# A change to a kernel

A Trainium2 kernel in Tile. Each change is traced through the code before it is run; then its result is given, and at the end why.

## The inputs

From the reference program:

~~~python
D_MODEL = 1024
BATCH = 1
SEQ = 1024
DEPTH = 2
HEAD_DIM = 64
N_HEADS = D_MODEL // HEAD_DIM
N_KV_HEADS = 4
GROUP = N_HEADS // N_KV_HEADS
HQ = N_HEADS * HEAD_DIM
HKV = N_KV_HEADS * HEAD_DIM
N_A_LAYERS = DEPTH // 2
N_B_LAYERS = DEPTH - N_A_LAYERS
SWA_WINDOW = 128
Q_BLOCK = 128
N_BRANCH = 3
CMP_LEN = 32
CMP_STRIDE = 16
CMP_HIDDEN = 256
SEL_BLOCK = 64
SEL_TOP = 8
SEL_FORCE_LOCAL = 2
SEL_CHUNK = 32
NSA_WINDOW = 512
NUM_BUCKETS = 32
MAX_DISTANCE = 128
EPS = 1e-6
NEG = -1e30
FORCE_BONUS = 1e6
A_IN = 2 * HQ + 2 * HKV
B_IN = HQ + N_BRANCH * N_HEADS + N_BRANCH * HQ
kernel_name = "yoco_swa_sink_nsa_hybrid"
_drawn_inputs = setup_inputs
def setup_inputs(seed: int = 0) -> dict:
    key = jax.random.key(seed)
    ks = jax.random.split(key, 24)
    f32 = jnp.float32
    nrm = lambda k, shape, s: jax.random.normal(k, shape, f32) * s
    return {
        "x": nrm(ks[0], (BATCH, SEQ, D_MODEL), 1.0),
        "rel_table": nrm(ks[1], (NUM_BUCKETS, N_HEADS), 0.5),
        "a_norm": 1.0 + nrm(ks[2], (N_A_LAYERS, D_MODEL), 0.02),
        "a_w_in": nrm(ks[3], (N_A_LAYERS, D_MODEL, A_IN), D_MODEL ** -0.5),
        "a_q_gain": 1.0 + nrm(ks[4], (N_A_LAYERS, HEAD_DIM), 0.02),
        "a_k_gain": 1.0 + nrm(ks[5], (N_A_LAYERS, HEAD_DIM), 0.02),
        "a_sink": nrm(ks[6], (N_A_LAYERS, N_HEADS), 1.0),
        "a_w_out": nrm(ks[7], (N_A_LAYERS, HQ, D_MODEL), HQ ** -0.5),
        "kv_norm": 1.0 + nrm(ks[8], (D_MODEL,), 0.02),
        "kv_w": nrm(ks[9], (D_MODEL, 2 * N_BRANCH * HKV), D_MODEL ** -0.5),
        "kv_k_gain": 1.0 + nrm(ks[10], (N_BRANCH, HEAD_DIM), 0.02),
        "cmp_k_pos": nrm(ks[11], (CMP_LEN, HEAD_DIM), 0.1),
        "cmp_k_w1": nrm(ks[12], (CMP_LEN * HEAD_DIM, CMP_HIDDEN), (CMP_LEN * HEAD_DIM) ** -0.5),
        "cmp_k_w2": nrm(ks[13], (CMP_HIDDEN, HEAD_DIM), CMP_HIDDEN ** -0.5),
        "cmp_v_pos": nrm(ks[14], (CMP_LEN, HEAD_DIM), 0.1),
        "cmp_v_w1": nrm(ks[15], (CMP_LEN * HEAD_DIM, CMP_HIDDEN), (CMP_LEN * HEAD_DIM) ** -0.5),
        "cmp_v_w2": nrm(ks[16], (CMP_HIDDEN, HEAD_DIM), CMP_HIDDEN ** -0.5),
        "b_norm": 1.0 + nrm(ks[17], (N_B_LAYERS, D_MODEL), 0.02),
        "b_w_in": nrm(ks[18], (N_B_LAYERS, D_MODEL, B_IN), D_MODEL ** -0.5),
        "b_q_gain": 1.0 + nrm(ks[19], (N_B_LAYERS, HEAD_DIM), 0.02),
        "b_w_out": nrm(ks[20], (N_B_LAYERS, HQ, D_MODEL), HQ ** -0.5),
    }
def setup_inputs(seed=0):
    import zlib
    import numpy as np
    out = dict(_drawn_inputs(seed))
    spreads = {}
    factors = {'a_norm': 8.0,
     'a_q_gain': 8.0,
     'a_k_gain': 8.0,
     'a_sink': 7.599,
     'kv_norm': 8.0,
     'kv_k_gain': 8.0,
     'cmp_k_pos': 8.0,
     'cmp_v_pos': 13.44,
     'b_norm': 8.0,
     'b_q_gain': 8.0}
    for name, (base, spread) in spreads.items():
        noise = np.random.default_rng([zlib.crc32(name.encode()), seed]).standard_normal(out[name].shape)
        drawn = base * np.exp(spread * noise) if base else spread * noise
        out[name] = __import__('jax').numpy.asarray(drawn.astype(out[name].dtype))
    for name, factor in factors.items():
        out[name] = (out[name] * factor).astype(out[name].dtype)
    return out
~~~

## The kernel

This version passes the check below. Parts that the changes do not touch are left out, as marked.

~~~python
import math
from contextlib import ExitStack
import numpy as np
import concourse.bass as bass
import concourse.tile as tile
from concourse import mybir
from concourse._compat import with_exitstack
F32 = mybir.dt.float32
F32R = mybir.dt.float32r
I32 = mybir.dt.int32
AF = mybir.ActivationFunctionType
ALU = mybir.AluOpType
# ... lines 13 to 17 left out
D = 1024
NT = S // P
KC = D // P
NH = 16
# ... lines 22 to 31 left out
SLOT = 1024
KEYS = (0, 2), (2, 4), (4, NT)
def _bcast(ap, n, axis):
    shape = list(ap.shape)
# ... lines 36 to 44 left out
class Plan:
# ... lines 46 to 51 left out
    def buf(self, ring):
        self.made[ring] = k = self.made.get(ring, -1) + 1
        return {"ring": ring, "left": 0, "at": 0.0, "k": k}
    def op(self, eng, cost, fn, after=(), new=(), use=(), prio=0.0, lat=0.2, shy=0.0, behind=(), held=0.0):
        engs = eng if isinstance(eng, dict) else {eng: cost}
        o = {"engs": engs, "fn": fn, "after": [x for x in after if x], "new": list(new), "prio": prio, "lat": lat, "shy": shy, "held": held}
        o["behind"] = [x for x in behind if x]
        o["bufs"] = list(new) + list(use)
        o["n"] = len(self.ops)
        for b in o["bufs"]:
            b["left"] += 1
        self.ops.append(o)
        return o
    def run(self):
        nxt = {}
        for o in self.ops:
            o["wait"] = len(o["after"]) + len(o["behind"])
            o["at"] = 0.0
            for x in o["after"]:
# ... lines 71 to 77 left out
        while ready:
            best = None
            for o in ready:
                at = o["at"]
                count = {}
                for b in o["new"]:
# ... lines 84 to 89 left out
                    if k >= 0:
                        old = taken[r][k]
                        at = max(at, old["at"]) if not old["left"] else None
                        if at is None:
                            break
                if at is None:
# ... lines 96 to 98 left out
                if best is None or key < best[0]:
# ... lines 100 to 108 left out
            if o["held"]:
                free["DMA"] = max(start + 1.1, free.get("DMA", 0.0)) + o["held"]
# ... lines 111 to 122 left out
class Trunk:
    def __init__(self, ctx, tc, a):
# ... lines 125 to 127 left out
        self.turn, self.lasting, self.ready = 0, 1, []
# ... lines 129 to 131 left out
    def dense_psum(self):
        self.banks = {"mm": 6, "tp": 2}
        return self.psum("dense")
    def attention_psum(self):
        self.banks = {"mm": 3, "tp": 2, "ob": 2, "op": 1}
# ... lines 137 to 141 left out
    def bank(self, tag, name):
        pool = self.turns if tag == "tp" else self.ps
# ... lines 144 to 146 left out
    def tp(self, name):
        return self.bank("tp", name)
# ... lines 149 to 173 left out
    def plan_rsqrt(self, get, n, scale, name, c, after, new, use, prio):
        for k, step in enumerate(self.rsqrt_steps(get, n, scale, name, c)):
            after = [self.plan.op("DVE", 0.19, step, after, [] if k else new, use + (new if k else []), prio, 0.02)]
        return after[0]
# ... lines 178 to 182 left out
    def split(self, hi, lo, src, scale=None, low=None):
        nc = self.nc
        if scale is None:
            nc.scalar.copy(hi, src)
            (low or nc.vector).tensor_tensor(lo, src, hi.bitcast(F32), op=ALU.subtract)
# ... lines 188 to 192 left out
    def slot(self, name):
        k = self.turn % (self.wslots * self.lasting + self.wmore)
        self.turn += 1
        if k < self.wslots * self.lasting:
            return self.wp.tile([P, 2, SLOT], F32R, tag="w", name=name, bufs=self.wslots)
        return self.wx.tile([P, 2, SLOT], F32R, tag="wx", name=name, bufs=self.wmore)
    def load_w(self, w, c0, n, name, gain=None, rows=D):
        kk = SLOT // n
        slots = []
        for k0 in range(0, rows // P, kk):
            m = min(kk, rows // P - k0)
            sl = self.slot(f"w_{name}_{k0}")
            stg = self.wp.tile([P, SLOT], F32, tag="stage", name=f"ws_{name}_{k0}", bufs=self.stages)[:, : m * n]
            self.load_part(stg, w, c0, n, k0, m)
            if gain is None:
                self.split(sl[:, 0, : m * n], sl[:, 1, : m * n], stg)
            else:
                for k in range(m):
                    cols = slice(k * n, (k + 1) * n)
                    self.split(sl[:, 0, cols], sl[:, 1, cols], stg[:, cols], gain[:, k0 + k : k0 + k + 1])
            slots.append(sl)
        def get(z, k):
            return slots[k // kk][:, z, (k % kk) * n : (k % kk + 1) * n]
        return get
    def load_part(self, stg, w, c0, n, k0, m):
        r = k0 * P
# ... lines 219 to 225 stand in the diff
        for j, k0 in enumerate(range(0, rows // P, kk)):
            m = min(kk, rows // P - k0)
            c = {}
            slots.append(c)
            place = stage(j) if stage else None
            sb = plan.buf("stage") if place is None else None
            mine = own if j == 0 else None
            wb = None if mine else plan.buf("w")
            stgs, ws = ([b] if b else [] for b in (sb, wb))
            def load(c=c, place=place, k0=k0, m=m):
                if place is None:
                    place = self.wp.tile([P, SLOT], F32, tag="stage", name=f"ws_{name}_{k0}", bufs=self.stages)
                c["s"] = place[:, : m * n]
                self.load_part(c["s"], w, c0, n, k0, m)
            def high(c=c, k0=k0, m=m, mine=mine):
                sl = None if mine else self.slot(f"w_{name}_{k0}")
                c["w"] = mine() if mine else [sl[:, z] for z in (0, 1)]
                if gain is None:
                    nc.scalar.copy(c["w"][0][:, : m * n], c["s"])
                    return
                for k in range(m):
                    cols = slice(k * n, (k + 1) * n)
                    nc.scalar.activation(c["w"][0][:, cols], c["s"][:, cols], AF.Copy, scale=gain()[:, k0 + k : k0 + k + 1])
            def low(c=c, k0=k0, m=m):
                hi, lo = c["w"]
                if gain is None:
                    nc.vector.tensor_tensor(lo[:, : m * n], c["s"], hi[:, : m * n].bitcast(F32), op=ALU.subtract)
                    return
                for k in range(m):
                    cols = slice(k * n, (k + 1) * n)
                    nc.vector.scalar_tensor_tensor(
# ... lines 257 to 266 stand in the diff
            return slots[k // kk]["w"][z][:, (k % kk) * n : (k % kk + 1) * n]
        return get, made, bufs
    def proj_tok(self, ps, xt, i, w):
        h, o = divmod(i, 4)
        mm = self.nc.tensor.matmul
        for k in range(KC):
            xh, xl = (xt[h][:, z, k, o * P : (o + 1) * P] for z in (0, 1))
            mm(ps, xh, w(0, k), start=(k == 0), stop=False)
            mm(ps, xh, w(1, k), start=False, stop=False)
            mm(ps, xl, w(0, k), start=False, stop=(k == KC - 1))
    def plan_proj(self, c, xt, i, weights, xops, name, prio, parted=False, first=()):
        plan = self.plan
        w, made, bufs = weights
# ... lines 280 to 297 left out
        for n, (k, ys) in enumerate(order):
            need = [made[k][0] if 0 in ys else None, made[k][1] if 1 in ys else None]
            a = plan.op(
                "PE", 0.227 * (2 * (0 in ys) + (1 in ys)), run(k, ys, n == 0, n == len(order) - 1),
                [a] + need + xops[k // 4] + (list(first) if n == 0 else []), [] if n else [mb],
# ... lines 303 to 306 left out
    def plan_norm(self, c, j, x, after, xt, i, name, prio, gain=None, xbuf=()):
        nc, plan = self.nc, self.plan
        h, o = divmod(i, 4)
        def scale():
            y = c["y"][:, j : j + 1]
            if gain is not None:
                nc.vector.scalar_tensor_tensor(x(), x(), y, gain(), op0=ALU.mult, op1=ALU.mult)
# ... lines 314 to 316 left out
        a = plan.op("DVE", 1.31 if gain else 0.72, scale, after, [], ([chain] if chain else []) + list(xbuf), prio)
        out = []
        for k in (0, 4):
            u = {}
            tb = plan.buf("tp")
            def turn(k=k, u=u):
                u["t"] = self.tp(f"xt_{name}_{i}_{k}")
                for m in range(4):
                    nc.tensor.transpose(u["t"][:, m * P : (m + 1) * P], x()[:, (k + m) * P : (k + m + 1) * P], self.ident)
            def part(z, k=k):
                return xt[h][:, z, k : k + 4, o * P : (o + 1) * P]
            def high(u=u, part=part):
                nc.scalar.copy(part(0), u["t"].rearrange("p (j c) -> p j c", j=4))
            def low(u=u, part=part):
                nc.vector.tensor_tensor(
                    part(1), u["t"].rearrange("p (j c) -> p j c", j=4), part(0).bitcast(F32), op=ALU.subtract
                )
            t = plan.op("PE", 0.66, turn, [a], [tb], list(xbuf), prio + 0.1 * k)
            b = plan.op("ACT", 0.57, high, [t], [], [tb], prio + 0.1 * k)
            b = plan.op("DVE", 0.66, low, [b], [], [tb], prio + 0.1 * k)
# ... lines 337 to 351 left out
    def constants(self):
        nc, a, sm = self.nc, self.a, self.small
        dma = nc.gpsimd.dma_start
        c = self.table
        self.ident = c[:, :P]
        self.tri = c[:, P : 2 * P]
        self.force = c[:, 2 * P : 2 * P + 64].rearrange("p (t j) -> p t j", t=4)
        self.valid0 = c[:, 2 * P + 64 : 2 * P + 65]
        self.rows = r = sm.tile([22, P], F32, name="rows")
        for k, src in ((0, a["kv_norm"]), (KC, a["b_norm"][0])):
            dma(r[k : k + KC, :], src.rearrange("(k p) -> k p", p=P))
        for k, src in ((16, a["a_k_gain"]), (17, a["a_q_gain"]), (18, a["b_q_gain"]), (19, a["kv_k_gain"])):
            n = src.shape[0]
            dma(r[k : k + n, :].rearrange("n (z d) -> n z d", z=2), _bcast(src, 2, 1))
    def gains(self):
        nc = self.nc
        cols = self.small.tile([P, 22], F32, name="cols")
        t = self.tp("cols")
        nc.tensor.transpose(t[:, :22], self.rows, self.ident[:22, :22])
        nc.vector.tensor_copy(cols, t[:, :22])
        nc.vector.tensor_scalar(cols[:, 17:19], cols[:, 17:19], 0.125, None, op0=ALU.mult)
        self.gkv, self.gb = cols[:, :KC], cols[:, KC : 2 * KC]
        self.ak, self.aq, self.bq, *self.kg = (cols[:, k : k + 1] for k in range(16, 22))
    def bias_vectors(self, tmp):
        nc, a = self.nc, self.a
        dma = nc.gpsimd.dma_start
        tb = tmp.tile([32, NH], F32, name="tb", bufs=1)
        dma(tb, a["rel_table"])
        oh = tmp.tile([P, D], F32, tag="xn", name="oh", bufs=2)[:32, :VW]
        dma(oh, a["onehot"])
        sk = tmp.tile([P, 2, NH], F32, name="sk", bufs=1)
        dma(sk[:, 0, :], a["a_sink"][0].partition_broadcast(P))
        dma(sk[:, 1, :], a["rel_table"][31].partition_broadcast(P))
        pv = self.mm("pvec")
        nc.tensor.matmul(pv[:NH, :], tb, oh, start=True, stop=True)
        both = tmp.tile([P, D], F32, tag="xn", name="vecs", bufs=2)[:NH]
# ... lines 388 to 419 left out
    def turned(self, pool, qn, gain, tag, name):
        nc = self.nc
        n = qn.shape[1]
        t = self.tp(f"{tag}t_{name}")
        for j in range(0, n, P):
            nc.tensor.transpose(t[:, j : j + P], qn[:, j : j + P], self.ident)
        qs = pool.tile([P, 2, 512], F32R, tag="qs", name=f"{tag}s_{name}", bufs=2)
        self.split(qs[:, 0, :n], qs[:, 1, :n], t[:, :n], gain)
# ... lines 428 to 434 left out
    def plan_keys(self, pool, cs, bufs, ready, kd, gain, m, name, prio, gop=None):
        nc, plan = self.nc, self.plan
# ... lines 437 to 453 left out
        def turn():
            c["t"] = t = self.tp(f"kt_{nm}")
            for k in range(4):
                i, j = k % 2, k // 2
                nc.tensor.transpose(t[:, k * P : (k + 1) * P], c["n"][:, i * 256 + j * P : i * 256 + (j + 1) * P], self.ident)
        def high():
            c["ks"] = pool.tile([P, 2, 512], F32R, tag="qs", name=f"ks_{nm}", bufs=2)
            nc.scalar.activation(c["ks"][:, 0], c["t"], AF.Copy, scale=gain())
        def low():
            nc.vector.scalar_tensor_tensor(
                c["ks"][:, 1], c["t"], gain(), c["ks"][:, 0].bitcast(F32), op0=ALU.mult, op1=ALU.subtract
# ... lines 465 to 469 left out
        tb = plan.buf("tp")
# ... lines 471 to 476 left out
        a = plan.op("PE", 0.66, turn, [a], [tb], [nb], prio)
        a = plan.op("ACT", 0.57, high, [a, gop], [qb], [tb], prio)
        a = plan.op("DVE", 0.68, low, [a], [], [tb, qb], prio)
        plan.op("SP", 0.5, store, [a], [], [qb], prio, 2.2, held=1.46)
# ... lines 481 to 484 left out
    def query_chunk(self, pool, xt, w_in, cs, qd, name, gain, qgain, gates=None, w=None):
        nc = self.nc
        nq = 256 * len(cs)
        n = nq if gates is None else nq + 48
        w = w or self.load_w(w_in, cs[0] * 256, n, f"{name}{cs[0]}", gain)
        def unit(i):
            s = {}
            nm = f"{name}_{cs[0]}_{i}"
            def proj():
# ... lines 494 to 497 left out
                if gates is not None:
# ... lines 499 to 504 left out
            def turn():
                qs = self.turned(pool, s["n"], qgain, "q", nm)
                for k, c in enumerate(cs):
                    for z in range(2):
                        nc.sync.dma_start(
                            qd[c, i, :, :, z].rearrange("y d n -> d y n"),
                            qs[z * HD : (z + 1) * HD, :, k * 256 : (k + 1) * 256].bitcast(F32),
                        )
            return [[proj], [norm], [turn]]
# ... lines 514 to 532 left out
    def preload(self, w_in, firsts, gain):
        self.turn, self.lasting, more, self.wmore = 0, 1, self.wmore, 0
        self.ready = [self.load_w(w_in, c0, 256, f"pre{c0}", gain) for c0 in firsts]
        self.wmore = more
    def plan_z(self, pool, xt, w_in, c0, gain, uds, prio, nm):
        nc, plan = self.nc, self.plan
        mm = nc.tensor.matmul
        ws, cs, ends = [], [{}, {}], []
        wbs = [plan.buf("w") for _ in range(2)]
        have = self.ready.pop(0) if self.ready else None
        if have:
            ws = [plan.op("SP", 0.0, lambda: None, [], [wb], [], -99.0, 0.0) for wb in wbs]
        for q in range(0 if have else 2):
            ws.append(self.plan_split(
                lambda q=q: w_in[q * 512 : (q + 1) * 512, c0 : c0 + 256].rearrange("(k p) n -> p k n", p=P), 4,
                self.w_slot(cs[q], f"{nm}{q}"), [], [wbs[q]], [], prio, f"{nm}{q}",
                gain=None if gain is None else gain[:, 4 * q : 4 * q + 4],
            ))
        for z in range(2):
            bank = "mm" if have and z and self.zmm else "op"
            ob, tb = plan.buf(bank), plan.buf("zt")
# ... lines 554 to 570 left out
            for k in range(KC):
                a = plan.op(
                    "PE", 0.66, product(k), [a, ws[k // 4]], [] if k else [ob], [wbs[k // 4]] + ([ob] if k else []), prio,
# ... lines 574 to 576 left out
            a = plan.op("ACT", 0.5, tanh, [a], [tb], [ob], prio)
            a = plan.op("DVE", 0.61, join, [a], [], [tb, ob], prio)
            ends.append(plan.op("SP", 0.5, store, [a], [], [tb], prio, 2.2, held=0.73))
        return pe, ends
    def plan_split(self, src, kk, get, after, new, use, prio, nm, lat=3.5, gain=None):
        nc, plan = self.nc, self.plan
        sb = plan.buf("stage")
        c = {}
        def load():
            c["s"] = self.tile(self.wp, "stage", [P, SLOT], f"ws_{nm}")
            nc.sync.dma_start(c["s"].rearrange("p (k n) -> p k n", k=kk), src())
        a = plan.op("SP", 0.6, load, after, [sb], [], prio, lat, held=1.46)
        return self.plan_parts(lambda: c["s"], sb, get, [a], new, use, prio, gain, kk)
    def plan_parts(self, src, sb, get, after, new, use, prio, gain=None, kk=1):
        nc, plan = self.nc, self.plan
        def high():
            if gain is None:
                nc.scalar.copy(get()[:, 0], src())
                return
            n = SLOT // kk
            for k in range(kk):
                cols = slice(k * n, (k + 1) * n)
                nc.scalar.activation(get()[:, 0, cols], src()[:, cols], AF.Copy, scale=gain[:, k : k + 1])
        def low(e):
            w = get()
            self.engine(e).tensor_tensor(w[:, 1], src(), w[:, 0].bitcast(F32), op=ALU.subtract)
        def low_gain():
            n = SLOT // kk
            w = get()
            for k in range(kk):
                cols = slice(k * n, (k + 1) * n)
                nc.vector.scalar_tensor_tensor(
                    w[:, 1, cols], src()[:, cols], gain[:, k : k + 1], w[:, 0, cols].bitcast(F32),
                    op0=ALU.mult, op1=ALU.subtract,
                )
        a = plan.op("ACT", 0.95 if gain is None else 0.21 * kk + 0.8, high, after, new, [sb] + use, prio)
        if gain is not None:
            return plan.op("DVE", 0.14 * kk + 1.03, low_gain, [a], [], [sb] + new + use, prio)
        return plan.op({"DVE": 1.17, "POOL": 2.2}, 0, low, [a], [], [sb] + new + use, prio)
    def w_slot(self, c, nm):
        def get():
            if "w" not in c:
                c["w"] = self.tile(self.wp, "w", [P, 2, SLOT], f"w_{nm}", F32R)
            return c["w"]
        return get
    def plan_out(self, pool, w, gd, x, out, gops, pes, place, prio, rank, rms=None):
        nc, plan = self.nc, self.plan
        mm = nc.tensor.matmul
        c = {}
        slots = [[None] * 4 for _ in range(2)]
        sops = [[None] * 4 for _ in range(2)]
        wbufs = []
        def switch():
            c["w"] = place.tile([P, 4, 2, SLOT], F32R, tag="xt", name="wo", bufs=1)
        def weights(half, q, after):
# ... lines 632 to 636 left out
            sops[half][q] = self.plan_split(
                lambda: w[q * 256 : (q + 1) * 256, half * 512 : (half + 1) * 512].rearrange("(k p) n -> p k n", p=P),
                2, s["get"], after, new, [], prio if half else prio + self.wolate, f"wo{half}_{q}",
            )
        a = plan.op("SP", 0.0, switch, pes, [], [], prio, 0.0)
# ... lines 642 to 645 left out
        def tile(i, gops):
# ... lines 647 to 649 left out
            def rows():
                if "g" not in t:
                    t["g"] = self.tile(pool, "gs", [P, 2, SLOT], f"gs_{i}", F32R)
                return t["g"]
            if isinstance(gd, list):
                lo = self.plan_parts(lambda: gd[i]["g"], gd[i]["buf"], rows, gops, [gb], [], p)
            else:
                lo = self.plan_split(lambda: gd[i], KC, rows, gops, [gb], [], p, f"g{i}", 2.8)
# ... lines 658 to 663 left out
            for half in (1, 0):
                bank = "mm" if i == NT - 1 else self.obanks[half]
                xb, ob = plan.buf("xo"), plan.buf(bank)
                cols = slice(half * 512, (half + 1) * 512)
# ... lines 668 to 680 left out
                def load_x(cols=cols, half=half, u=u):
                    u["x"] = self.tile(pool, "xo", [P, 512], f"xo_{i}_{half}")
                    nc.sync.dma_start(u["x"], x(i)[:, cols])
                def add(u=u):
                    nc.vector.tensor_tensor(u["x"], u["ps"], u["x"], op=ALU.add)
                def store(cols=cols, u=u):
                    nc.sync.dma_start(out(i)[:, cols], u["x"])
# ... lines 688 to 692 left out
                xl = plan.op("SP", 0.5, load_x, gops, [xb], [], p, 2.5, held=0.73)
                a = lo
                for k in range(KC):
                    use = [gb] + ([ob] if k else []) + ([wbufs[k // 2]] if half else [])
                    a = plan.op("PE", 0.66, product(k), [a, sops[half][k // 2]], [] if k else [ob], use, p, shy=self.shy)
                a = plan.op("DVE", 0.61, add, [a, xl], [], [ob, xb], p)
                plan.op("SP", 0.5, store, [a], [], [xb], p, 2.2, held=0.73)
                if rms is not None:
                    sq.append(plan.op("ACT", 0.65, square, [a], [], [xb], p))
            if rms is not None:
                for step in [rsum] + self.rsqrt_steps(lambda: t["sum"], 1, 1.0 / D, f"o{i}", t) + [rput]:
# ... lines 704 to 706 left out
    def plan_query(self, pool, src, prio, ub, nm, pair=None):
        nc, plan = self.nc, self.plan
        c = {}
        def load():
            if pair is None:
                q = self.tile(pool, "qt", [P, 512], f"q_{nm}")
            else:
                if "t" not in pair:
                    pair["t"] = self.xr.tile([P, D], F32, tag="xr", name=f"q_{nm}", bufs=2)
# ... lines 716 to 723 left out
        if pair is None:
            qb = plan.buf("qt")
            return get, qb, plan.op("SP", 0.6, load, [], [qb, ub], [], prio, 2.3, held=0.73)
        if "op" not in pair:
            pair["buf"] = qb = plan.buf("xr")
            pair["op"] = op = plan.op("SP", 0.6, load, [], [qb, ub], [], prio, 2.3, held=0.73)
        else:
            qb = pair["buf"]
            op = plan.op("SP", 0.6, load, [], [ub], [qb], prio, 2.3, held=0.73, behind=[pair["op"]])
        return get, qb, op
    def plan_pv(self, pool, p, pb, v, vuse, o, ob, blocks, after, first, prio, nm, turned=None):
        nc, plan = self.nc, self.plan
# ... lines 736 to 740 left out
        for j in range(n):
            tb = plan.buf("tp")
            c = {}
            cols = slice(j * P, (j + 1) * P)
            def turn(j=j, c=c, cols=cols):
                c["t"] = t = self.tp(f"pt_{nm}_{j}")
                for g in range(GRP):
                    nc.tensor.transpose(t[:, g * P : (g + 1) * P], p()[:, g, cols], self.ident)
            def out(e, c=c, cols=cols):
                t = c["t"].rearrange("p (g c) -> p g c", g=GRP)
                nc.scalar.copy(p()[:, :, cols], t) if e == "ACT" else nc.vector.tensor_copy(p()[:, :, cols], t)
# ... lines 752 to 758 left out
            mine = [ob] if j == 0 and first is None else []
            turned = plan.op("PE", 0.43, turn, after, [tb] + mine, [pb], prio, behind=[turned])
            outs.append(plan.op({"ACT": 0.48, "DVE": 0.6}, 0, out, [turned], [], [tb, pb], prio))
            if (j + 1) * runs // n > j * runs // n:
                js = list(range(done, j + 1))
                done = j + 1
                last = plan.op(
                    "PE", 0.15 + 0.45 * len(js), lambda js=js, times=times: times(js), outs + [last], [], [pb, ob] + vuse, prio
# ... lines 767 to 769 left out
    def plan_spread(self, pool, get, rows, rd, u, ubuf, scale, after, prio, nm):
        nc, plan = self.nc, self.plan
        tb, rb, bb = plan.buf("tp"), plan.buf("rr"), plan.buf("rb")
        c = {}
        def turn():
            c["t"] = self.tp(f"rt_{nm}")
            nc.tensor.transpose(c["t"][:rows, :P], get(), self.ident)
        def out():
            c["r"] = self.tile(pool, "rr", [8, P], f"rr_{nm}")
            nc.scalar.activation(c["r"][:rows], c["t"][:rows, :P], AF.Copy, scale=scale)
        def store():
            nc.sync.dma_start(rd, c["r"][:rows])
        def load():
            c["b"] = b = self.tile(pool, "rb", [P, rows // 2, P], f"rb_{nm}")
            for z in range(2):
                src = bass.AP(
                    tensor=rd.tensor, offset=rd.offset + z * P, ap=[[0, HD], [2 * P, rows // 2], [1, P]]
# ... lines 787 to 790 left out
        a = plan.op("PE", 0.11, turn, after, [tb], [], prio)
        a = plan.op("ACT", 0.16, out, [a], [rb], [tb], prio)
        a = plan.op("SP", 0.5, store, [a], [], [rb], prio, 2.2)
        a = plan.op("SP", 1.0, load, [a], [bb], [], prio, 2.2, held=0.09 * rows)
        return plan.op("POOL", 0.16 * rows, times, [a] + ubuf[1:], [], [bb, ubuf[0]], prio)
# ... lines 796 to 799 left out
    def layer_a(self):
        nc, tc, a = self.nc, self.tc, self.a
        w_in = a["a_w_in"][0]
# ... lines 803 to 806 left out
        kv = tc.tile_pool(name="akv", bufs=1, side="right")
# ... lines 808 to 814 left out
        with ExitStack() as es:
# ... lines 816 to 820 left out
            p1 = first.enter_context(tc.tile_pool(name="a1", bufs=2, side="right", reuse_waits="tile"))
            dd = [tables.tile([P, GRP, 2 * P], F32, name=f"dd_a{h}") for h in range(NKV)]
            places = [t.rearrange("p g w -> p (g w)") for t in dd]
            gain = p1.tile([P, D], F32, name="gain", bufs=1)
            self.plan = plan = Plan(
                dict(self.banks, w=7, stage=self.stages, xr=2, kraw=2, sq=1, qn=2, qs=2, chain=3), ("mm", "tp")
            )
            with tc.manual_schedule():
# ... lines 829 to 835 left out
                def ident():
# ... lines 837 to 845 left out
                def gain_copy(z):
                    return lambda: nc.scalar.copy(gain[:, z * 512 : (z + 1) * 512], gc[z])
                xs, loads = {}, {}
                def plan_load(i, prio):
                    xb = plan.buf("xr") if i in (0, 1, 6, 7) else None
                    def load():
                        if xb:
                            xs[i] = self.xr.tile([P, D], F32, tag="xr", name=f"x_{i}", bufs=2)
                        elif i < 4:
                            xs[i] = p1.tile([P, D], F32, tag="xn", name=f"x_{i}", bufs=2)
                        else:
                            xs[i] = places[i - 4]
# ... lines 858 to 864 stand in the diff
                    gb = plan.buf("mm")
# ... lines 866 to 872 stand in the diff
                    plan_load(i, 10.0 * i - 80)
                waq = self.plan_weights(w_in, 0, 512, "aq0", 55.0)
                xops = {}
                for tiles in ((0,), (1,), (2, 3), (4, 5), (6, 7)):
                    i0 = tiles[0]
                    cb = plan.buf("chain")
                    c = {"buf": cb}
                    prio = 10.0 * i0 - 22
                    def square(j, i, c=c, n=len(tiles), i0=i0):
                        def run():
                            if j == 0:
                                c["ss"] = self.st.tile([P, n], F32, tag="ss", name=f"ss_a{i0}")
                            junk = p1.tile([P, D], mybir.dt.bfloat16, tag="jk", name=f"jk_a{i}", bufs=1)
# ... lines 886 to 888 left out
                    for j, i in enumerate(tiles):
                        op, xb = loads[i]
                        sq.append(plan.op("ACT", 1.25, square(j, i), [op] + sq, [] if j else [cb], xb + ([cb] if j else []), prio))
                    y = self.plan_rsqrt(lambda c=c: c["ss"], len(tiles), 1.0 / D, f"a{i0}", c, sq, [], [cb], prio)
                    for j, i in enumerate(tiles):
                        xops[i] = self.plan_norm(
                            c, j, lambda i=i: xs[i], [y, iop] + gops, xt, i, "a", 10.0 * i - 15, lambda: gain, loads[i][1]
                        )
                cs, pbufs, ends = [], [], []
                for i in range(NT):
                    c = {}
                    steps, mb = self.plan_proj(c, xt, i, wkv, xops[i], f"akv_{i}", 10.0 * i, parted=i < 2)
                    cs.append(c)
                    pbufs.append(mb)
                    ends.append(steps[-1])
                    def values(i=i, c=c):
                        nc.scalar.copy(v[:, :, i, :], c["ps"][:, 256:].rearrange("p (h d) -> p h d", d=HD))
                    plan.op("ACT", 0.36, values, [ends[i]], [], [mb], 10.0 * i + 5)
                    if i == 1:
                        gop = plan.op("PE", 0.15, self.gains, [ends[0], iop], [], [], 5.0)
                    if i % 2:
                        self.plan_keys(
                            p1, cs[i - 1 :], pbufs[i - 1 :], ends[i - 1 :], kd, lambda: self.ak, i // 2, "a", 10.0 * i + 5, gop
                        )
                plan.run()
            waq = waq[0]
            self.bias_vectors(p1)
            for cs in ((0, 1), (2, 3)):
                pipeline(self.query_chunk(p1, xt, w_in, cs, qd, "aq", None, self.aq, w=None if cs[0] else waq))
                for h in cs:
                    t = dd[h]
                    nc.sync.dma_start(t, self.bias[h * GRP : (h + 1) * GRP].rearrange("g p w -> p g w"))
                    nc.vector.tensor_tensor(t[:, :, :P], t[:, :, :P], _bcast(self.tri, GRP, 1), op=ALU.add)
            first.close()
            kp = left.enter_context(tc.tile_pool(name="keys", bufs=1))
            ks = [kp.tile([P, 2, S], F32R, name=f"k_a{h}") for h in range(NKV)]
            for c in range(4):
                if c == 1:
                    self.preload(w_in, [1536 + (self.zfirst + k) * 256 for k in range(2)], None)
                    self.turn = self.lasting = 0
                w = self.load_w(w_in, 1536 + c * 256, 256, f"az{c}")
# ... lines 930 to 940 left out
        with tc.tile_pool(name="a2", bufs=2, reuse_waits="tile") as p2:
            self.plan_a(p2, xt, qd, uz, rd, v, list(zip(ks, dd)), x1, lambda i: x_in[i], out)
# ... lines 943 to 945 left out
    def plan_a(self, pool, xt, qd, uzd, rd, v, quads, x1, x, out):
        nc, a = self.nc, self.a
        self.plan = plan = Plan(dict(
            self.banks, w=self.wslots, unit=8, uz=5, qt=4, p=4, rr=3, rb=2, xr=2, zt=2, gs=2, xo=3, stage=self.stages,
        ), ("mm", "tp"))
# ... lines 951 to 958 left out
        for i in range(NT):
            for h in range(NKV):
                after = zs.get(h, []) if i >= 4 else []
                gops[i].append(self.plan_unit_a(pool, i, h, qd[h, i], uzd[h, i], rd[h, i], gsrc[i], v, quads[h], after))
# ... lines 963 to 966 left out
        plan.shun = {"DVE": self.shun}
        with self.tc.manual_schedule():
            plan.run()
    def plan_unit_a(self, pool, i, h, qd, uzd, rd, gsrc, v, quad, after):
        nc, plan, st = self.nc, self.plan, pool
        nm = f"a{i}_{h}"
        prio = 4.0 * i + h
# ... lines 974 to 1024 left out
        def close():
            if "g" not in gsrc:
                gsrc["g"] = self.xr.tile([P, D], F32, tag="xr", name=f"g_{nm}", bufs=2)
# ... lines 1028 to 1030 left out
        for j in range(2):
            mb = plan.buf("mm")
            a = first = plan.op("PE", n / 600.0, scores(j), [qop], [mb] + ([] if j else [pb]), [qb], prio, behind=[first])
# ... lines 1034 to 1039 left out
        ld = plan.op("SP", 0.5, load_u, [qop] + after, [zb], [], prio, 2.2, held=0.36)
        tm = self.plan_spread(pool, lambda: c["r"], GRP, rd, lambda: c["uz"], [zb, ld], 0.5, [r], prio, nm)
        o, _ = self.plan_pv(
            pool, lambda: c["p"], pb, lambda: v[:, h], [], out, ob, list(range(b0, i + 1)), es[:GRP], None, prio, nm
# ... lines 1044 to 1051 left out
    def plan_compress(self, pool, w1, w2, pos, e, tokens, name, prio):
        nc, plan = self.nc, self.plan
        mm = nc.tensor.matmul
        c = {"us": [], "ph": {}}
        def load():
# ... lines 1057 to 1060 left out
        def turn():
            c["t"] = t = self.tp(f"pos_{name}")
            nc.tensor.transpose(t[:, :16], c["pos"], self.ident[:16, :16])
        def clear():
            nc.vector.memset(e()[:, :, :, 256:].bitcast(F32), 0.0)
        def part(z):
# ... lines 1067 to 1069 left out
        def high():
            nc.scalar.copy(part(0), src())
        def low():
            nc.vector.tensor_tensor(part(1), src(), part(0).bitcast(F32), op=ALU.subtract)
# ... lines 1074 to 1086 left out
        ld = plan.op("SP", 1.0, load, [], [], [], prio - 40, 2.5, held=0.3)
        tb = plan.buf("tp")
        a = plan.op("PE", 0.1, turn, [ld], [tb], [], prio - 30)
        z = plan.op("DVE", 0.17, clear, [tokens[0]], [], [], prio - 30)
        a = plan.op("ACT", 0.2, high, [a, z], [], [tb], prio - 30)
        a = plan.op("DVE", 0.2, low, [a], [], [tb], prio - 30)
        w, made, bufs = self.plan_weights(w1, 0, 256, f"{name}w", prio - 20, rows=2048)
        pb = [plan.buf("mm") for _ in range(2)]
        after = [a] + tokens
        for k in range(16):
            a = plan.op("PE", 0.74, product(k), after + list(made[k]), [] if k else pb, bufs[k] + (pb if k else []), prio)
            after = [a]
        ends = []
        for m in range(2):
# ... lines 1101 to 1118 left out
            b = plan.op("DVE", 0.17, bias, after, [], [pb[m]], prio)
            b = plan.op("DVE", 0.38, add, [b], [vb], [pb[m]], prio)
            b = plan.op("ACT", 0.38, tanh, [b], [nb], [vb], prio)
            ends.append(plan.op("DVE", 0.38, join, [b] + ends, [], [vb, nb], prio))
            c["buf", m] = vb
        return ends, c
    def plan_tokens(self, pool, c, mb, ready, es, i, prio):
        nc, plan = self.nc, self.plan
        out = []
        for z in range(2):
            u = {}
            db, tb = plan.buf("dup"), plan.buf("tp")
# ... lines 1131 to 1134 left out
            def turn(z=z, u=u):
                u["t"] = t = self.tp(f"ct_{z}_{i}")
                for h in range(NKV):
                    nc.tensor.transpose(t[:, h * P : (h + 1) * P], u["d"][:, h].rearrange("p a d -> p (a d)"), self.ident)
# ... lines 1139 to 1143 left out
            def high(y, parts=parts):
# ... lines 1145 to 1148 left out
            def low(y, parts=parts):
# ... lines 1150 to 1154 left out
            a = plan.op("PE", 0.66, turn, [a], [tb], [db], prio)
            steps = []
            for y in range(2):
                b = plan.op("ACT", 0.36, high(y), [a], [], [tb], prio)
                steps.append(plan.op("DVE", 0.42, low(y), [b], [], [tb], prio))
            out.append(steps)
        return out
    def shared_kv(self, xt, p1, w_in):
        nc, tc, a, ctx = self.nc, self.tc, self.a, {}
        kw = a["kv_w"]
        gain = lambda: self.gkv
        self.plan = plan = Plan(
            dict(self.banks, w=7, stage=self.stages, xk=4, kraw=2, sq=1, qn=2, qs=2, chain=3, vt=2, hb=2, dup=3),
            ("mm", "tp", "kraw", "sq", "qn", "qs", "chain", "vt", "dup"),
# ... lines 1169 to 1178 left out
        for i in range(NT):
            c = {"y": None}
            xb = plan.buf("xk")
            def load(i=i, c=c):
                c["y"] = self.r1[:, i : i + 1]
                c["x"] = xk.tile([P, D], F32, tag="xk", name=f"xk_{i}", bufs=4)
                nc.sync.dma_start(c["x"], self.x1d[i])
            ld = plan.op("SP", 0.45, load, [], [xb], [], 10.0 * i - 99, 2.3, held=1.9)
            xops[i] = self.plan_norm(c, 0, lambda c=c: c["x"], [ld], xt, i, "kv", 10.0 * i - 15, None, [xb])
        def branch(b, weights, prio, first=None):
            cs, bufs, ends = [], [], []
            for i in range(NT):
                c = {}
                steps, mb = self.plan_proj(
                    c, xt, i, weights, xops[i], f"bkv{b}_{i}", prio + 10.0 * i, first=first if first and i > 1 else ()
                )
                cs.append(c)
                bufs.append(mb)
                ends.append(steps[-1])
                vb = plan.buf("vt")
                def values(e, i=i, c=c):
                    c["v"] = pool_v(i)
                    src = c["ps"][:, 256:]
                    nc.scalar.copy(c["v"], src) if e == "ACT" else nc.vector.tensor_copy(c["v"], src)
                def pool_v(i):
                    return p1.tile([P, 256], F32, tag="vt", name=f"vt{b}_{i}", bufs=2)
                def store(i=i, c=c):
                    nc.sync.dma_start(
                        self.vd[b][:, :, i, :].rearrange("h p d -> p h d"), c["v"].rearrange("p (h d) -> p h d", d=HD)
                    )
                x = plan.op({"ACT": 0.36, "DVE": 0.4}, 0, values, [ends[i]], [vb], [mb], prio + 10.0 * i + 5)
                plan.op("SP", 0.4, store, [x], [], [vb], prio + 10.0 * i + 5, 2.2, held=0.4)
                if i % 2:
                    self.plan_keys(
# ... lines 1213 to 1219 stand in the diff
            return [self.xr.tile([P, D], F32, tag="xr", name=f"own_{z}", bufs=2).bitcast(F32R) for z in range(2)]
        w0, made0, bufs0 = self.plan_weights(kw[: 2 * P], 1024, 512, "own", 120.0, gain, rows=2 * P, own=own)
        tokens = [[], []]
        for i in range(NT):
            c = {}
            steps, mb = self.plan_proj(c, xt, i, wc, xops[i], f"c_{i}", 100.0 + 10.0 * i)
            for z, ops in enumerate(self.plan_tokens(p1, c, mb, [steps[-1], sw], es, i, 105.0 + 10.0 * i)):
                tokens[z] += ops
        kend, rk = self.plan_compress(
            p1, a["cmp_k_w1"], a["cmp_k_w2"], a["cmp_k_pos"], lambda: es()[0], [sw] + tokens[0], "ck", 200.0
# ... lines 1230 to 1233 left out
        w1, made1, bufs1 = self.plan_weights(kw[2 * P :], 1024, 512, "bkv1", 235.0, lambda: self.gkv[:, 2:], rows=D - 2 * P)
        wkv = lambda z, k: w0(z, k) if k < 2 else w1(z, k - 2)
        c = {}
        def key_out():
            c["ps"] = ps = self.tp("ck2")
# ... lines 1239 to 1255 left out
        def key_turn():
            c["t"] = t = self.tp("ckt")
            for m in range(2):
                nc.tensor.transpose(t[:, m * P : (m + 1) * P], c["d"][:, m].rearrange("p a d -> p (a d)"), self.ident)
# ... lines 1260 to 1269 left out
        mb, kb, sb, cb, db, tb = (plan.buf(x) for x in ("tp", "kraw", "sq", "chain", "dup", "tp"))
        x = plan.op("PE", 0.5, key_out, kend, [mb], [rk["buf", m] for m in range(2)], 225.0)
# ... lines 1272 to 1276 left out
        x = plan.op("PE", 0.4, key_turn, [x], [tb], [db], 225.0)
        x = plan.op("ACT", 0.45, key_high, [x], [], [tb], 225.0)
        plan.op("DVE", 0.5, key_low, [x], [], [tb], 225.0)
        def value_out():
            c["vps"] = ps = self.tp("cv2")
# ... lines 1282 to 1296 left out
        mb = plan.buf("tp")
        x = plan.op("PE", 1.7, value_out, vend, [mb], [rv["buf", m] for m in range(2)], 245.0)
        plan.op("ACT", 0.5, value_put, [x], [], [mb], 245.0)
        branch(1, (wkv, made0 + made1, bufs0 + bufs1), 240.0, vend)
        w3 = self.plan_weights(w_in, 3 * 256, 304, "bq3", 290.0, lambda: self.gb)
# ... lines 1302 to 1305 left out
    def plan_branch(self, pool, nm, cq, qb, qop, k, kbufs, kops, b0, i, near, nbuf, nop, far, fop, tag, width, prio):
        nc, plan, st = self.nc, self.plan, pool
# ... lines 1308 to 1326 left out
        def bias_far(g, at, nf, reg, s):
            def run():
# ... lines 1329 to 1333 left out
                if term is None:
# ... lines 1335 to 1361 left out
        for g in range(GRP):
            at, reg, ms = 0, 0, []
            for nbk in banks:
# ... lines 1365 to 1367 left out
                a = plan.op("PE", 2 * nbk * 0.054, scores(g, at, nbk, s), [qop] + [kops[m] for m in pieces], [mb] + new, [qb] + [kbufs[m] for m in pieces], prio, behind=[first])
# ... lines 1369 to 1385 left out
    def plan_b(self, pool, early, xt, qd, uzd, rd, gd, gates, x1, x, out):
        nc, a = self.nc, self.a
        self.plan = plan = Plan(dict(
            self.banks, w=self.wslots, unit=5, v0=2, v1=2, dd=1, cb=1, uz=2, xr=2, pc=1, pf=1, ns=1,
            pt=2, rr=2, rb=1, g=2, pw=2, psl=1, zt=2, gs=2, xo=3, stage=self.stages,
            **{f"k{b}{m}": 1 for b in range(2) for m in range(len(KEYS))},
        ), ("mm", "tp", "pt"))
        pes, zs = [], {}
        for c in range(self.zfirst, NKV):
            for b in range(3):
                pe, ends = self.plan_z(
                    pool, xt, a["b_w_in"][0], 1072 + b * D + c * 256, self.gb,
# ... lines 1398 to 1400 left out
                zs[c] = zs.get(c, []) + ends
        gops = [[] for _ in range(NT)]
        keys = [early.tile([P, 2, S], F32R, name=f"k{b}", bufs=1) for b in range(2)]
        for h in range(NKV):
            quad = self.plan_quad_b(early, h, keys)
            for i in range(NT):
                after = zs.get(h, []) if i >= 4 else []
                pair = pair if i % 2 else {}
                gops[i].append(
                    self.plan_unit_b(
                        pool, i, h, qd[h, i], pair, uzd[h, i], rd[h, i], gd[i, :, 2 * h : 2 * h + 2], gates[i], quad, keys, after
# ... lines 1412 to 1417 left out
        plan.shun = {"DVE": self.shun}
        with self.tc.manual_schedule():
            plan.run()
    def plan_quad_b(self, pool, h, keys):
        nc, plan = self.nc, self.plan
        prio = 8 * h - 4.0
        c = {}
        bufs, ops = {}, {}
        for b in (1, 0):
# ... lines 1427 to 1431 left out
            for m, (k0, k1) in enumerate(KEYS):
# ... lines 1433 to 1435 left out
                ops["k", b].append(plan.op("SP", 1.0, load_k, [], [kb], [], prio + 2 * m, 2.5, held=0.37 * (k1 - k0)))
            ops["v", b] = plan.op("SP", 0.5, load_v, [], [vb], [], prio, 2.5, held=0.73)
            bufs["v", b] = vb
        bufs["dd"], bufs["cb"] = plan.buf("dd"), plan.buf("cb")
        def load():
# ... lines 1441 to 1446 left out
        ops["dd"] = plan.op("SP", 0.5, load, [], [bufs["dd"]], [], prio - 1, 2.5, held=1.46)
        ops["cb"] = plan.op("DVE", 0.4, cmp_bias, [ops["dd"]], [bufs["cb"]], [bufs["dd"]], prio)
        return c, bufs, ops
    def plan_unit_b(self, pool, i, h, qd, pair, uzd, rd, gd, gates, quad, keys, after):
        nc, plan, st = self.nc, self.plan, pool
        nm = f"b{i}_{h}"
        prio = 8.0 * h + i
        hs = slice(4 * h, 4 * h + 4)
        ck, bufs, ops = quad
# ... lines 1456 to 1517 left out
        def cmp_turn():
            c["t"] = t = self.tp(f"ptc_{nm}")
            for j in range(2):
                nc.tensor.transpose(
                    t[:, j * P : (j + 1) * P], c["pc"][:, 2 * j : 2 * j + 2, :].rearrange("p g c -> p (g c)"), self.ident
# ... lines 1523 to 1532 left out
        mb, tb, xb, mb2 = (plan.buf(x) for x in ("mm", "tp", "pt", "mm"))
        nb = None
        a = plan.op("PE", 0.43, cmp_scores, [qop], [mb, cbuf], [qb], prio)
# ... lines 1536 to 1548 left out
        ld = plan.op("SP", 0.5, load_u, [qop] + after, [zb], [], prio, 2.2, held=1.09)
        a = plan.op("PE", 0.22, cmp_turn, [a], [tb, xb], [cbuf], prio)
        a = plan.op({"ACT": 0.26, "DVE": 0.34}, 0, cmp_out, [a], [], [tb, xb], prio)
        a = plan.op("PE", 0.43, cmp_v, [a, ld], [mb2, gb], [xb], prio)
        gop = plan.op("DVE", 0.34, cmp_close, [a, ld], [], [mb2, zb, gb], prio)
# ... lines 1554 to 1600 left out
    def build(self):
# ... lines 1602 to 1611 left out
        self.turns = self.ctx.enter_context(tc.tile_pool(name="turns", bufs=1, space=PSUM, reuse_waits="tile"))
# ... lines 1613 to 1629 left out
        w_in = a["b_w_in"][0]
        self.turn = self.wslots
        with ExitStack() as es:
            p1 = es.enter_context(tc.tile_pool(name="b1", bufs=2, side="right", reuse_waits="tile"))
# ... lines 1634 to 1637 left out
            early = left.enter_context(tc.tile_pool(name="early", bufs=1, reuse_waits="tile"))
# ... lines 1639 to 1656 left out
        with tc.tile_pool(name="b2", bufs=2, side="right", reuse_waits="tile") as p2:
# ... lines 1658 to 1709 left out
~~~

## The check

Each version is built for the chip and then run in the instruction-level simulator with its race detector on. The run must end, and the outputs must be finite and agree with the reference within bounds. A version can fail by a data race, a semaphore race, a deadlock, NaN or inf, wrong values, a read of memory that it has not written, or a refusal by the build. The simulator fills memory that was never written with NaN and refuses most reads of bytes that still belong to an earlier tile. Tile gives a tile its slot at its first write; tiles of one tag take their slots in the order in which the code first writes them, while other ready work may be reordered; a deadlock over slots is found when the kernel is built.

## Change 1, to the kernel above

~~~diff
--- before.py
+++ after.py
@@ -219,7 +219,7 @@
         self.nc.sync.dma_start(
             stg.rearrange("p (k n) -> p k n", k=m), w[r : r + m * P, c0 : c0 + n].rearrange("(k p) n -> p k n", p=P)
         )
-    def plan_weights(self, w, c0, n, name, prio, gain=None, rows=D, stage=None, own=None):
+    def plan_weights(self, w, c0, n, name, prio, gain=None, rows=D, stage=None, own=None, early=None):
         nc, plan = self.nc, self.plan
         kk = SLOT // n
         slots, made, bufs = [], [], []
@@ -257,10 +257,11 @@
                         lo[:, cols], c["s"][:, cols], gain()[:, k0 + k : k0 + k + 1], hi[:, cols].bitcast(F32),
                         op0=ALU.mult, op1=ALU.subtract,
                     )
-            a = plan.op("SP", 0.5, load, [], stgs, [], prio + 0.01 * j, 2.5, held=2.0 * m * n / SLOT)
             part = m * n / SLOT
-            a = plan.op("ACT", part if gain is None else 0.15 * m + 0.9 * part, high, [a], ws, stgs, prio + 0.01 * j)
-            b = plan.op("DVE", 1.22 * part if gain is None else 0.1 * m + 1.25 * part, low, [a], [], stgs + ws, prio + 0.01 * j)
+            pr = prio[j] if isinstance(prio, list) else prio + 0.01 * j
+            a = plan.op("SP", 0.5, load, [], stgs, [], pr if early is None else early + 0.01 * j, 2.5, held=2.0 * part)
+            a = plan.op("ACT", part if gain is None else 0.15 * m + 0.9 * part, high, [a], ws, stgs, pr)
+            b = plan.op("DVE", 1.22 * part if gain is None else 0.1 * m + 1.25 * part, low, [a], [], stgs + ws, pr)
             made += [(a, b)] * m
             bufs += [ws] * m
         def get(z, k):
@@ -858,7 +859,7 @@
                         nc.sync.dma_start(xs[i], x_in[i])
                     loads[i] = plan.op("SP", 0.45, load, [], [xb] if xb else [], [], prio, 2.3, held=1.5), [xb] if xb else []
                 plan_load(0, -100)
-                iop = plan.op("SP", 0.4, ident, [loads[0][0]], [], [], -99, 2.2, held=0.3)
+                iop = plan.op("SP", 0.4, ident, [], [], [], -99, 2.2, held=0.3)
                 plan_load(1, -98)
                 gops = []
                 for z in range(2):
@@ -866,7 +867,7 @@
                     g = plan.op("PE", 1.95, gain_row(z), [], [gb], [], -50)
                     gops.append(plan.op("ACT", 0.57, gain_copy(z), [g], [], [gb], -50))
                 wkv = self.plan_weights(
-                    w_in, 1024, 512, "akv", -97, stage=lambda j: places[j] if j >= 2 else None
+                    w_in, 1024, 512, "akv", [-11.0, -4.0, -3.5, -3.0], stage=lambda j: places[j] if j >= 2 else None, early=-97.0
                 )
                 plan.op("SP", 0.4, masks, [], [], [], -90, 2.2)
                 for i in range(2, NT):
@@ -1213,7 +1214,7 @@
                         p1, cs[i - 1 :], bufs[i - 1 :], ends[i - 1 :], self.kd[b], lambda: self.kg[1 + b], i // 2, f"b{b}",
                         prio + 10.0 * i + 5,
                     )
-        branch(0, self.plan_weights(kw, 512, 512, "bkv0", -98.0, gain), 0.0)
+        branch(0, self.plan_weights(kw, 512, 512, "bkv0", -5.0, gain, early=-98.0), 0.0)
         wc = self.plan_weights(kw, 0, 512, "ckv", 50.0, gain)
         sw = plan.op("SP", 0.0, swap, [x for i in range(NT) for y in xops[i] for x in y], [], [], -100.0, 0.0)
         def own():
~~~

### Trace

1. The hunks in order.
(a) `plan_weights` gains a parameter `early=None`.
(b) The three ops of a chunk get new priorities: `high` and `low` take `pr`, which is `prio[j]` for a list. The load takes `early + 0.01 * j` when `early` is given. `part` moves up above the load and `held` becomes `2.0 * part`. Rings touched: "stage", "w".
(c) `iop`, the op that runs `ident`, loses its `after` entry `loads[0][0]`.
(d) "akv" passes `[-11.0, -4.0, -3.5, -3.0]` and `early=-97.0`; tags "stage" and "w", plus `places[2]` and `places[3]`.
(e) "bkv0" passes `-5.0` and `early=-98.0`, where both roles had -98.0.

2. Python names and indices. `part = m * n / SLOT` now stands above its first use. With n = 512, `kk = 1024 // 512 = 2`. For akv, `range(0, 8, 2)` gives j = 0, 1, 2, 3, and the list has four entries, so `prio[3] = -3.0` is the last legal index. `held` for m = 2 is 2.0 * 1.0 = 2.0, the old value. The other callers (aq0, ckv, own, bkv1, bq3 and the compress weights) pass a number and leave `early` None, so `pr = prio + 0.01 * j` serves load, high and low as before. The name `early` in `plan_b` belongs to another function.

3. Can a moved priority reverse producer and consumer? Within a chunk the edges remain: `high` has `[a]` with a the load, and `low` has `[a]` with a the high. `made += [(a, b)] * m` still carries high and low, and the projection has `need = [made[k][0] ..., made[k][1] ...]`. A later `high` therefore cannot be passed by a matmul: the ready set is filled by `o["wait"]`, which counts `after` and `behind`. The bytes of `c["s"]` and `c["w"]` are written before they are read on any priority.

4. Akv staging by hand. j = 0 and j = 1 have `place` None and take "stage". j = 2 and j = 3 use `places[2]` and `places[3]`. `xs[i] = places[i - 4]` is reached only for i = 4 and 5, since 0, 1, 6, 7 take "xr" and 2, 3 take "xn"; that gives `places[0]` and `places[1]`. Does the longer wait between load and split let another tile overwrite `places[2]`? No x tile names it. The bias DMA into `dd[h]` is coded after `plan.run()`, hence after `low` has read it, and Tile orders that write after the reads. No overlap appears.

5. Slots of "stage" and "w". The loads run at -97.00 to -96.97 and the aq0 loads at 55.00 to 55.03, so akv's two stage buffers come first, as created. Each is released by its own `low`, which needs only its `high` and a "w" buffer. "w" counts 7. The akv highs (-11 to -3) precede the aq0 highs (55 to 55.03), so the first four go to akv, three to aq0, and the eighth waits for the last reader of akv chunk 0, a projection. Can that projection wait for aq0? Its `need` names only akv's `made` and `xops`, so the wait has an end. Whether a ring is served by creation or by taking, both orders agree here. `self.slot` counts `self.turn` inside `high`, in emission order, which stays akv 0..3 then aq0 0..3.

6. Does delaying the splits strand the x tiles? "xr" 6 needs tile 0's users done: square, `scale`, and two turns. `scale`, and the turns through it, wait on `[y, iop] + gops`, `square` waits on its load, and none waits on a weight. The chains of the five norm groups are likewise released by `scale` without weights. The "mm" banks taken by projections need weights that hold or get "w" slots as in step 5. No circle closes.

7. The removed edge of `iop`. Who relied on ident following x_0? The body of `ident` is left out; the printed users of its result that name `iop` are the norm transposes, through `scale`, and `gop` with `[ends[0], iop]`; the key transposes follow these through the projections. Both name `iop` itself, not `loads[0]`. The edge ordered two DMA issues. x_0 goes into an "xr" tile; `self.ident = c[:, :P]` is a slice of `self.table`. These are different tiles, so no shared bytes depended on it. The Trainium skill's DMA page says two DMAs through the same engine are not ordered and that the completion semaphore is what a reader must have; Tile emits those semaphores for each reader. `gain_row` has `after` `[]` before and after, so it did not rely on this edge either.

8. A hidden "tp" tile: `gains` calls `self.tp("cols")`, but its op lists no buffer, so the plan does not count it. If both banks were held by tiles whose copies are emitted later, the PE transpose would wait for a DVE `low` queued behind the `tensor_copy` of `cols`: a deadlock that depends on schedule. Does the new order make that happen? By `held`, the DMA ends lie near x_0 2.6, ident 2.9, x_1 4.4, the four weights 6.4, 8.4, 10.4, 12.4, x_2 13.9, x_3 15.4. Tiles 0 and 1 finish their four turns near 10. Weight 3 splits near 12.4 to 15, so `ends[0]` falls near 15 to 16 and `gains` (5.0) beats projection 1 (10.0). Tiles 2 and 3 share one chain, so their turns wait for x_3, two squares, the rsqrt steps and `scale`, near 20. The banks look empty at `gains`. The rough clock leaves about 4 µs of margin, though the lines that form the key are left out.

9. bkv0 in `shared_kv`. Loads are at -98.00 to -97.97; splits are at -5.00 to -4.97, below tile 0's norm (-15) and beside tile 1's (-5). ckv loads and splits at 50, so "stage" and "w" are still taken by bkv0 first. The eighth "w", ckv chunk 3, waits for branch 0's projections, which need only bkv0. The "xk" buffers are freed by the norm turns without weights. `gain` reads `self.gkv`, written by `gains` in layer A. `sw` waits for all `xops`, which never wait for bkv0. Here every `tp` call printed in the plan has its `plan.buf("tp")`.

10. Forecast. The change alters choice among ready ops and drops one edge that no printed reader uses. The riskiest new access is the identity load unlinked from x_0, closed by `[y, iop] + gops` and `[ends[0], iop]`. The residual risk is the uncounted `cols` tile of step 8, which the estimated clock places in an idle gap. A pass is expected.

Verdict before the run: it passes the check (chance of passing: 86 in 100).

### Result

The version deadlocked.

~~~text
DeadlockException: Deadlock detected!
Tile oh_759 (needed by I-760, InstDMACopy from kernel.py::382) is waiting for a slot of tag 'xn' of pool 'a1' (bufs=2); all of that tag's slots are held by x_2_146, x_3_148.
Tile cols_282 (needed by I-283, InstMatmult from kernel.py::371) is waiting for a slot of tag 'tp' of pool 'turns' (bufs=2); all of that tag's slots are held by xt_a_1_0_257, xt_a_1_4_272.
Tile ws_aq0_4_343 (needed by I-344, InstDMACopy from kernel.py::219) is waiting for a slot of tag 'stage' of pool 'w' (bufs=2); all of that tag's slots are held by ws_aq0_0_200, ws_aq0_2_208.
If the tiles on a line above must be live at the same time, raise bufs= for their tag or give some of them another tag.
  line 1707, in kernel: with tile.TileContext(nc, schedule_with_timeline_sim=True) as tc:
~~~

## Trying a fix

Step 8 found this: cols_282, first written by I-283, is the uncounted "tp" tile, and xt_a_1_0_257 and xt_a_1_4_272 hold both slots. Its estimate of empty banks failed. The oh_759 and ws_aq0_4_343 lines likely follow. A repair must count `cols` in the ring.

~~~diff
--- before.py
+++ after.py
@@ -907,5 +907,5 @@
                     plan.op("ACT", 0.36, values, [ends[i]], [], [mb], 10.0 * i + 5)
                     if i == 1:
-                        gop = plan.op("PE", 0.15, self.gains, [ends[0], iop], [], [], 5.0)
+                        gop = plan.op("PE", 0.15, self.gains, [ends[0], iop], [plan.buf("tp")], [], 5.0)
                     if i % 2:
                         self.plan_keys(
~~~

The plan can now emit `gains` only when a "tp" slot's earlier tile has all its uses emitted, so the `low` that frees the slot stands before the `tensor_copy` of `cols` on DVE. The norm copies that free it need neither `gop` nor a weight, so the wait ends. The added risk is that the buffer shifts the schedule and exposes another uncounted tile, perhaps in a left-out line. Chance of passing: 90 in 100.

The patched version passed the check.

The run confirms that counting `cols` in "tp" clears the deadlock, and nothing later in the check failed; the patched version was not run on a chip. It cures the fault with one buffer and keeps each hunk of change 1. It gives up the freedom to emit `gains` while the last readers of both older "tp" tiles are still to be emitted. That the 'xn' and 'stage' lines followed fits the pass, but was not tested alone. The try said that a repair must count `cols`. That is too strict: edges that keep a slot free when `gains` is emitted would serve too. The try also rests in part on left-out lines: the printed part of `run` holds an op back while the old buffer of its slot has uses left, but the lines that choose the slot are not printed.

## Why change 1 failed

The deciding rule: a tile takes its slot at its first write, and inside `tc.manual_schedule()` each engine issues its instructions in the order written, so the build deadlocks when the slot can be freed only by an instruction written behind one that waits for that write. The planner counts a tile against its ring only when some op lists it as a buffer; otherwise only an edge or another counted buffer can keep an older tile's readers ahead of that write. The op of `gains` listed no buffer, and its edges `[ends[0], iop]` do not wait for the copies of tile 1, so before the change no buffer protected these lines; only the emission order did. The new priorities, the dropped `iop` edge, or both moved that order, and the run does not separate them.

On a chip. The build stops while the instructions are being ordered, so no program exists and nothing reaches a chip.

The trace in hindsight. Step 8 found the uncounted tile and the right cycle, then dismissed it: "The banks look empty at `gains`." Its times came from a hand clock that used mostly DMA `held` figures and left the ACT and DVE queues unsummed. Both banks in fact belonged to tile 1. The printed code already gave the hazard: empty buffer lists on an op that calls `self.tp`, in a change that reorders its neighbours. With no buffer in the plan to exclude the overlap, an estimated margin could not close it.

Step 6, "No circle closes", considered "xr", chains and "mm" but not this tile. Step 10 ranked the identity load as the riskiest access and this tile only as a residual risk, and its forecast of a pass was wrong. The patched version turns the missing protection into a counted slot, so it no longer rests on that clock.

To carry over. When a change moves priorities or drops an edge in a planned schedule, list each op whose function allocates a tile that its buffer lists omit, from a tag whose slots tiles of other ops also take, and treat it as open unless an edge or a counted buffer, not an estimated time, keeps the slots free.
